# A change to a kernel

A Trainium2 kernel in raw Bass. Each change is traced through the code before it is run; then its result is given, and at the end why.

## The inputs

From the reference program:

~~~python
D_MODEL = 1024
BATCH = 1
SEQ = 512
DEPTH = 1
NORM_EPS = 1e-6
N_MOD = 6
RW_HEADS = 8
RW_HEAD_DIM = 64
RW_WIDTH = RW_HEADS * RW_HEAD_DIM
RW_DECAY_LORA = 64
RW_AAA_LORA = 64
RW_GATE_LORA = 128
RW_GN_EPS = 64e-5
RW_COLS = 3 * RW_WIDTH + RW_DECAY_LORA + RW_AAA_LORA + RW_GATE_LORA
NSA_HEADS = 8
NSA_KV_GROUPS = 2
NSA_HPG = NSA_HEADS // NSA_KV_GROUPS
NSA_HEAD_DIM = 64
NSA_WIDTH = NSA_HEADS * NSA_HEAD_DIM
NSA_KV_WIDTH = NSA_KV_GROUPS * NSA_HEAD_DIM
NSA_N_BRANCH = 3
NSA_COLS = NSA_WIDTH + 6 * NSA_KV_WIDTH + NSA_N_BRANCH * NSA_HEADS
CMP_LEN = 32
CMP_STRIDE = 16
CMP_RATIO = CMP_LEN // CMP_STRIDE
CMP_HIDDEN = 256
SEL_BLK = 64
SEL_RATIO = SEL_BLK // CMP_STRIDE
SEL_TOPN = 16
WINDOW = 512
Q_BLK = 128
ROPE_THETA = 10000.0
MASK_NEG = -1e30
SEL_FORCE = 1e9
N_BRANCHES = 2
MERGE_COLS = N_BRANCHES * D_MODEL
IN_COLS = RW_COLS + NSA_COLS + MERGE_COLS
N_EXPERT_GROUPS = 4
EXPERTS_PER_GROUP = 8
N_EXPERTS = N_EXPERT_GROUPS * EXPERTS_PER_GROUP
~~~

The reference program's inputs, by name, type and shape:

~~~text
x: float32 [1, 512, 1024]
c: float32 [1, 1024]
w_ada: float32 [1, 1024, 6144]
b_ada: float32 [1, 6144]
norm_mix_g: float32 [1, 1024]
w_in: float32 [1, 1024, 5144]
rwkv_mu: float32 [1, 1792]
rwkv_w0: float32 [1, 512]
rwkv_w2: float32 [1, 64, 512]
rwkv_a0: float32 [1, 512]
rwkv_a2: float32 [1, 64, 512]
rwkv_g2: float32 [1, 128, 512]
rwkv_kk: float32 [1, 512]
rwkv_ka: float32 [1, 512]
rwkv_rk: float32 [1, 8, 64]
rwkv_ln_w: float32 [1, 512]
rwkv_ln_b: float32 [1, 512]
cmp_pe_k: float32 [1, 32, 64]
cmp_w1_k: float32 [1, 2048, 256]
cmp_w2_k: float32 [1, 256, 64]
cmp_pe_v: float32 [1, 32, 64]
cmp_w1_v: float32 [1, 2048, 256]
cmp_w2_v: float32 [1, 256, 64]
p_rwkv: float32 [1, 512, 1024]
p_nsa: float32 [1, 512, 1024]
w_out: float32 [1, 1024, 1024]
norm_ffn_g: float32 [1, 1024]
w_router_grp: float32 [1, 1024, 4]
b_router_grp: float32 [1, 4]
w_router_exp: float32 [1, 1024, 32]
b_router_exp: float32 [1, 32]
moe_w_gate: float32 [1, 32, 1024, 512]
moe_w_up: float32 [1, 32, 1024, 512]
moe_w_down: float32 [1, 32, 512, 1024]
norm_final_g: float32 [1024]
~~~

## The kernel

This version passes the check below. Parts that the changes do not touch are left out, as marked.

~~~python
from contextlib import ExitStack
import numpy as np
import concourse.bass as bass
from concourse import mybir
P = 128
D = 1024
T = 512
NT = T // P
KD = D // P
RW = 512
HEADS = 8
HD = 64
# ... lines 13 to 66 left out
    seen = np.concatenate([end, [T]])[None, :] <= np.arange(T)[:, None]
# ... lines 68 to 79 left out
    at, cols, n, common = {}, [], 0, 0
    for k in sorted(parts, key=late):
        at[k] = (n, n + parts[k].shape[1])
# ... lines 83 to 127 left out
def build(nc, A, out):
    consts_np, at, NC = constants()
# ... lines 130 to 141 left out
    with ExitStack() as top:
# ... lines 143 to 970 left out
        csum = alloc(stage2, "csum", [P, 2, NT * CT])
        gseen = alloc(stage2, "gseen", [P, 2, NT, CT])
        causal_bf = alloc(stage2, "causal_bf", [P, P], BF16)
        ident_bf = alloc(stage2, "ident_bf", [P, P], BF16)
        ynT = ring_slot(0)[:, 0:CT * T].rearrange("p (j t) -> p j t", j=CT)
        (a_bf, a_qT, a_q, a_kT, a_k, a_sc, a_dve, a_cad, a_csub, a_cex, a_cp, a_cT, a_cTe, a_S, a_mx, a_ex, a_rc, a_scl, a_TR,
         a_evD, a_evA, a_PV, a_o, a_oe) = (
            sem(f"a_{n}") for n in ("bf qT q kT k sc dve cad csub cex cp cT cTe S mx ex rc scl TR "
                                    "evD evA PV o oe").split())
        a_col = sem("a_col")
        items = [(j, i, b) for j in range(CT) for i in (3, 0, 2, 1) for b in range(2)]
        NI = len(items)
        GI = NI // CT
        LAG = 3
        def rows_of(t):
            return P * (items[t][1] + 1)
        with nc.Block() as block:
            @block.sync
            def _(sp):
                load_units(sp, index["w1v"] + 1, index["wo0"])
                sp.wait_ge(s_xst, 16 * 2 * P // SUB)
                sp.dma_start(mod_dram, mod[0:1, 3:5, :]).then_inc(a_col, 16)
                sp.wait_ge(a_col, 16)
                sp.dma_start(mcol[:, :, :], mod_dram[0].rearrange("s (p k) -> p s k", k=KD)).then_inc(a_col, 16)
                sp.wait_ge(a_col, 32)
            @block.gpsimd
            def _(pool):
                for t in range(NI):
                    j, i, _ = items[t]
                    pool.wait_ge(a_rc, t + 1)
                    pool.wait_ge(a_ex, t + 1)
                    for g in range(2):
                        h3 = 3 * (4 * g + j) + 1 + items[t][2]
                        p_ = prob[t % 4][:, g, 0:rows_of(t)]
                        ins = pool.tensor_scalar(p_, p_, gate[:, i, h3:h3 + 1], rsum[:, t % 4, g:g + 1], ALU.mult, ALU.mult)
                    ins.then_inc(a_scl, 1)
            @block.vector
            def _(dve):
                link = Chain(dve, a_dve)
                dve.tensor_copy(causal_bf[:, :], C("causal")).then_inc(a_bf, 1)
                dve.tensor_copy(ident_bf[:, :], C("ident")).then_inc(a_bf, 1)
                for g in range(2):
                    gt = gate[:, :, :].rearrange("p i (h b) -> p i h b", b=3)[:, :, 4 * g:4 * g + 4, 0]
                    link(dve.tensor_tensor(gseen[:, g, :, :], gt, C("cseen").unsqueeze(2).to_broadcast([P, NT, CT]), ALU.mult))
                for b in range(2):
                    dve.wait_ge(a_kT, b + 1)
                    dve.tensor_copy(kT[:, b, :], ps[:, 4 + b, :]).then_inc(a_k, 1)
                def cells(g):
                    return pcs[:, g, :].rearrange("p (i j n) -> p i j n", i=NT, j=CT)
                def rows(g):
                    return pcs[:, g, :].rearrange("p (m n) -> p m n", n=32)
                def compressed(step):
                    for g in range(2):
                        if step == 0:
                            dve.wait_ge(a_sc, 1)
                            mask = C("cmask").rearrange("p (i n) -> p i n", i=NT).unsqueeze(2).to_broadcast([P, NT, CT, 32])
                            link(dve.tensor_tensor(cells(g), ps[:, 6 + g, :].rearrange("p (i j n) -> p i j n", i=NT, j=CT),
                                                   mask, ALU.add))
                            dve.sem_inc(a_cad, 1)
                        elif step == 1:
                            link(dve.tensor_reduce(cmx[:, g, :], rows(g), AX, ALU.max))
                        elif step == 2:
                            dve.tensor_tensor(rows(g), rows(g), cmx[:, g, :].unsqueeze(2).to_broadcast([P, NT * CT, 32]),
                                              ALU.subtract).then_inc(a_csub, 1)
                        elif step == 3:
                            dve.wait_ge(a_cex, g + 1)
                            link(dve.tensor_reduce(csum[:, g, :], rows(g), AX, ALU.add))
                            link(dve.reciprocal(csum[:, g, :], csum[:, g, :]))
                            link(dve.tensor_tensor(csum[:, g, :], csum[:, g, :],
                                                   gseen[:, g, :, :].rearrange("p i j -> p (i j)"), ALU.mult))
                        elif step == 4:
                            dve.tensor_tensor(rows(g), rows(g), csum[:, g, :].unsqueeze(2).to_broadcast([P, NT * CT, 32]),
                                              ALU.mult).then_inc(a_cp, 1)
                for t in range(NI + LAG):
                    if t < NI:
                        dve.wait_ge(a_S, t + 1)
                        if t >= 4:
                            dve.wait_ge(a_ex, t - 3)
                        dve.tensor_reduce(mx[:, t % 4, :], ps[:, 2 * (t % 2):2 * (t % 2) + 2, 0:rows_of(t)], AX, ALU.max,
                                          negate=True).then_inc(a_mx, 1)
# ... lines 1051 to 1064 stand in the diff
                    act.wait_ge(a_qT, i + 1)
                    act.activation(qT[:, :, P * i:P * i + P], ps[:, i, :].rearrange("p (j t) -> p j t", j=CT),
                                   ACT.Copy, scale=HD ** -0.5).then_inc(a_q, 1)
                for t in range(NI + LAG + 2):
                    if t == 8:
                        act.wait_ge(a_cT, 1)
                        act.activation(pcT[:, :, :], ps[:, 4:6, :], ACT.Copy).then_inc(a_cTe, 1)
                    e = t - LAG
                    if 0 <= e < NI and e % 2 == 1:
                        act.wait_ge(a_TR, e + 1)
                        if e >= 2:
                            act.wait_ge(a_PV, e - 1)
                        act.activation(probT[e % 2][:, :, 0:rows_of(e)], ps[:, 4:6, 0:rows_of(e)], ACT.Copy).then_inc(a_evA, 1)
                    if t < NI:
                        act.wait_ge(a_mx, t + 1)
                        if t >= 4:
                            act.wait_ge(a_TR, t - 3)
                        n = rows_of(t)
                        for g in range(2):
                            ins = act.activation(prob[t % 4][:, g, 0:n], ps[:, 2 * (t % 2) + g, 0:n], ACT.Exp,
                                                 bias=mx[:, t % 4, g:g + 1], accum_out=rsum[:, t % 4, g:g + 1])
                        ins.then_inc(a_ex, 1)
                    if t == 4:
                        for g in range(2):
                            act.wait_ge(a_csub, g + 1)
                            act.activation(pcs[:, g, :], pcs[:, g, :], ACT.Exp).then_inc(a_cex, 1)
                    o = (t - LAG - 1) // GI - 1
                    if o >= 0 and (t - LAG - 1) % GI == 0:
                        act.wait_ge(a_o, o + 1)
                        act.activation(ynT[:, o, :], ps[:, 6 + o % 2, :], ACT.Copy).then_inc(a_oe, 1)
            @block.tensor
            def _(pe):
                ident = C("ident")
                for i in range(NT):
                    for j in range(CT):
                        ins = pe.transpose(ps[:, i, P * j:P * j + P], q[:, i, P * j:P * j + P], ident)
                    ins.then_inc(a_qT, 1)
                for b in range(2):
                    for i in range(NT):
                        ins = pe.transpose(ps[:, 4 + b, P * i:P * i + P], kv[:, i, 256 * b:256 * b + P], ident)
                    ins.then_inc(a_kT, 1)
                def compressed_scores():
                    for i in range(NT):
                        for j in range(CT):
                            for g in range(2):
                                r = slice(HD * g, HD * g + HD)
                                m = CT * i + j
                                ins = pe.matmul(ps[:, 6 + g, 32 * m:32 * m + 32], qT[r, j, P * i:P * i + P], kcT[r, :],
                                                start=True, stop=True)
                    ins.then_inc(a_sc, 1)
                pe.wait_ge(a_q, NT)
                pe.wait_ge(a_k, 2)
                pe.wait_ge(a_bf, 2)
                def scores(t):
                    j, i, b = items[t]
                    if t >= 2:
                        pe.wait_ge(a_ex, t - 1)
                    for g in range(2):
                        r = slice(HD * g, HD * g + HD)
                        pe.matmul(ps[:, 2 * (t % 2) + g, 0:rows_of(t)], qT[r, j, P * i:P * i + P], kT[r, b, 0:rows_of(t)],
                                  start=True, stop=False)
                    for g in range(2):
                        ins = pe.matmul(ps[:, 2 * (t % 2) + g, P * i:P * i + P], ident_bf[:, :], causal_bf[:, :], start=False,
                                        stop=True)
                    ins.then_inc(a_S, 1)
                def evicted(t):
                    pe.wait_ge((a_evD, a_evA)[t % 2], t // 2 + 1)
                def turned(t):
                    pe.wait_ge(a_scl, t + 1)
                    if t:
                        evicted(t - 1)
                    for g in range(2):
                        for k in range(items[t][1] + 1):
                            ins = pe.transpose(ps[:, 4 + g, P * k:P * k + P], prob[t % 4][:, g, P * k:P * k + P], ident)
                    ins.then_inc(a_TR, 1)
                def weighted(t):
                    j, i, b = items[t]
                    evicted(t)
                    first, last = t % GI == 0, t % GI == GI - 1
                    if first:
# ... lines 1145 to 1191 left out
        q_ld, q_yc, q_sq, q_v, q_s, q_yb, q_done, q_g, q_fin = (
# ... lines 1193 to 1201 left out
        def norm_step(dve, link, i, step):
            m_ = hm[:, i, :].rearrange("p (c b) -> p c b", b=2)
            y4 = y[:, i, :, :].rearrange("p c (b d) -> p c b d", b=2)
            if step == 0:
# ... lines 1206 to 1211 left out
            elif step == 1:
# ... lines 1213 to 1215 left out
            elif step == 2:
# ... lines 1217 to 1220 left out
            elif step == 3:
                dve.wait_ge(q_ld, 48)
                link(dve.tensor_tensor(yc, yc, lnw[:, :], ALU.mult))
            else:
                dve.wait_ge(q_yb, i + 1)
                dve.tensor_tensor(yr(i), by_tile(yc), by_tile(yb[:, :]), ALU.add).then_inc(q_done, 1)
        def norm_square(act, i):
            act.wait_ge(q_yc, i + 1)
            act.activation(ysq, yc, ACT.Square).then_inc(q_sq, 1)
        def norm_root(act, i):
            act.wait_ge(q_v, i + 1)
            act.activation(hs_[:, i, :], hv[:, i, :], ACT.Sqrt).then_inc(q_s, 1)
        def norm_bonus(pool, link, i):
            pool.wait_ge(q_ld, 48)
            if i:
                pool.wait_ge(q_done, i)
            link(pool.tensor_tensor(by_head(yb[:, :]), by_head(vt[:, i, :]),
                                    bonus[:, i, :].unsqueeze(2).to_broadcast([P, HEADS, HD]), ALU.mult))
            pool.tensor_tensor(yb[:, :], yb[:, :], lnb[:, :], ALU.add).then_inc(q_yb, 1)
        chunk = top.enter_context(ExitStack())
        y = rT.rearrange("p c (i t) -> p i c t", i=NT)
        gb = [alloc(chunk, f"gb{q_}", [P, 2, 4, 2, P]) for q_ in range(2)]
        gk = [alloc(chunk, f"gk{q_}", [P, 2, 4, 2, P]) for q_ in range(2)]
        xf = [alloc(chunk, f"xf{q_}", [P, 2, 4, P]) for q_ in range(2)]
        xm, t1 = ([alloc(chunk, f"{n}{q_}", [P, 2, 4, HD]) for q_ in range(2)] for n in ("xm", "t1"))
        xd, xdT = (alloc(chunk, n, [P, NT, 2, CT, SUB]) for n in ("xd", "xdT"))
        kb = alloc(chunk, "kb", [P, 2, RW])
        state = alloc(chunk, "state", [P, CT, HD])
        wsb, usb = (alloc(chunk, n, [P, HEADS, HD])[:, :, :] for n in ("wsb", "usb"))
        g_gr, g_ge, g_xd, g_x0, g_diag, g_t1, g_t1D, g_t1A, g_x1, g_x1D, g_x1A = (
            sem(f"g_{n}") for n in "gr ge xd x0 diag t1 t1D t1A x1 x1D x1A".split())
        g_ng, g_ne = sem("g_ng"), sem("g_ne")
        g_t2, g_t2e, g_x2, g_x2e = (sem(f"g_{n}") for n in "t2 t2e x2 x2e".split())
        g_kb, g_kbe, g_w, g_we, g_u, g_ue, g_y, g_ye, g_s, g_se, g_dve, g_pool = (
            sem(f"g_{n}") for n in "kb kbe w we u ue y ye s se dve pool".split())
        halves = (slice(0, HD), slice(HD, P))
        def sub(n):
            return slice(SUB * n, SUB * n + SUB)
        def b_load(c, m, p_):
            return 16 * (c // 2) + 4 * (c % 2) + 2 * m + p_
        def k_load(c, m, p_):
            return b_load(c, m, p_) + 8
        def k_bank(m, p_):
            return (6, 0)[m] + p_
        def b_bank(c, m, p_):
            if c < 2:
                return 4 * c + 2 * m + p_
            return (0, 1)[p_] if (c, m) == (3, 0) else (3, 7)[p_]
        def nsa_product(pe, n, bank):
            i, j = n // 2, n % 2
            for k in range(4):
                ins = pe.matmul(ps[:, bank, :], ynT[:, k, P * i:P * i + P], slot("p_nsa", 4, D)[:, k, 512 * j:512 * j + 512],
                                start=(k == 0), stop=(k == 3))
            return ins
        def nsa_kept(n):
            return ring_slot(0)[:, CT * T + 512 * (n - 2):CT * T + 512 * (n - 2) + 512]
        def wide8(bank, n=HD):
            return ps[:, bank, 0:8 * n].rearrange("p (b j t) -> p b j t", b=2, j=4)
        with nc.Block() as block:
            @block.sync
            def _(sp):
                for m, d_ in enumerate((xd, xdT)):
                    sp.dma_start(d_[:, :, :, :, :].rearrange("p c b j t -> p (c b j t)"), inv_dram[m]).then_inc(g_xd, 16)
                sp.dma_start(lnw[:, :], A["rwkv_ln_w"][0].partition_broadcast(P)).then_inc(q_ld, 16)
                sp.dma_start(lnb[:, :], A["rwkv_ln_b"][0].partition_broadcast(P)).then_inc(q_ld, 16)
                sp.dma_start(g2[:, :], A["rwkv_g2"][0]).then_inc(q_ld, 16)
                sp.wait_ge(q_ld, 48)
                sp.wait_ge(g_xd, 32)
            @block.gpsimd
            def _(pool):
                link = Chain(pool, g_pool)
                for q_ in range(2):
                    pool.memset(xm[q_][halves[0], :, :, :], 0.0).then_inc(g_x0, 1)
                for q_ in range(2):
                    pool.memset(xf[q_][:, :, :, :], 0.0).then_inc(g_x0, 1)
                pool.wait_ge(g_x0, 4)
                pool.wait_ge(g_xd, 32)
                def diagonals(c):
                    q_ = c % 2
                    if c >= 2:
                        pool.wait_ge(g_t2, q_ + 1)
                        pool.wait_ge(g_u, q_ + 1)
                    for n in range(2):
                        pool.tensor_copy(xm[q_][sub(n), :, :, sub(n)], xd[sub(n), c, :, :, :]).then_inc(g_diag, 1)
# ... lines 1305 to 1313 stand in the diff
            def _(dve):
                link = Chain(dve, g_dve)
                a_ = at["incl"][0]
                mask = cst[:, a_:a_ + 2 * P].unsqueeze(1).to_broadcast([P, 2, 2 * P])
                def gram_out(dst, load, bank, m, p_):
                    dve.wait_ge(g_gr, load + 1)
                    dve.tensor_tensor(dst[:, p_, 2 * m:2 * m + 2, :, :].rearrange("p j a t -> p j (a t)"),
                                      ps[:, bank, :].rearrange("p (j n) -> p j n", j=2), mask, ALU.mult).then_inc(g_ge, 1)
                def b_out(c, m):
                    for p_ in range(2):
                        gram_out(gb[c % 2], b_load(c, m, p_), b_bank(c, m, p_), m, p_)
                def k_out(c, m):
                    for p_ in range(2):
                        gram_out(gk[c % 2], k_load(c, m, p_), k_bank(m, p_), m, p_)
                def low_rows(k, q_):
                    dve.wait_ge(g_t1, 2 * k + q_ + 1)
                    dve.tensor_copy(t1[q_][sub(1), :, :, 0:SUB], wide8(2 + q_, SUB)[sub(1), :, :, :]).then_inc(g_t1D, 1)
                def low_block(k, q_):
                    dve.wait_ge(g_x1, 2 * k + q_ + 1)
                    dve.wait_ge(g_x0, 4)
                    dve.tensor_copy(xm[q_][sub(1), :, :, 0:SUB], wide8(4 + q_, SUB)[sub(1), :, :, :]).then_inc(g_x1D, 1)
                def normed(i, step):
                    if step == 0:
                        dve.wait_ge(g_ye, 2 * (i + 1))
                    norm_step(dve, link, i, step)
                def w_out(c):
                    dve.wait_ge(g_w, c + 1)
                    for p_ in range(2):
                        link(dve.tensor_copy(wsb.rearrange("p (j b) d -> p b j d", b=2)[:, p_, :, :],
                                             ps[:, 0 + p_, 0:256].rearrange("p (j d) -> p j d", j=4)))
                    dve.sem_inc(g_we, 1)
                def state_out(c):
                    dve.wait_ge(g_s, c + 1)
                    for p_ in range(2):
                        r0 = HD * p_
                        new = ps[r0:r0 + HD, 6, :].rearrange("p (c n) -> p c n", c=CT)[:, :, r0:r0 + HD]
                        st = state[r0:r0 + HD, :, :]
                        if c:
                            link(dve.tensor_tensor(st, st, new, ALU.add))
                            new = st
                        link(dve.tensor_tensor(st, new, carry[r0:r0 + HD, :, c:c + 1].to_broadcast([HD, CT, HD]),
                                               ALU.mult))
                    dve.sem_inc(g_se, 1)
                for c in range(2):
# ... lines 1358 to 1380 stand in the diff
                    if k:
                        normed(1, 2)
                        normed(1, 3)
                        normed(1, 4)
                    state_out(2 * k)
                    w_out(2 * k + 1)
                    if k == 0:
                        dve.wait_ge(g_y, 1)
                        b_out(2, 0)
                        state_out(1)
                        b_out(2, 1)
# ... lines 1392 to 1398 stand in the diff
                    dve.wait_ge(q_g, i + 1)
                    dve.tensor_tensor(yr(i), yr(i), by_tile(ps[:, i, :]), ALU.mult).then_inc(q_fin, 1)
                for step in range(5):
                    normed(2, step)
                normed(NT - 1, 0)
                gated(0)
                normed(NT - 1, 1)
                gated(1)
                normed(NT - 1, 2)
                gated(2)
                normed(NT - 1, 3)
                normed(NT - 1, 4)
                gated(NT - 1)
            @block.scalar
            def _(act):
                for k in range(2):
                    for q_ in range(2):
                        n = 2 * k + q_
                        act.wait_ge(g_ng, n + 1)
                        act.activation(nsa_kept(n + 2), ps[:, (0, 1, 6, 0)[n], :], ACT.Copy).then_inc(g_ne, 1)
# ... lines 1419 to 1438 stand in the diff
                            act.activation(kb[:, m, :], ps[:, 6 + m, :], ACT.Copy).then_inc(g_kbe, 1)
                        act.wait_ge(g_u, c + 1)
                        act.activation(usb, ps[:, 2, :].rearrange("p (h d) -> p h d", h=HEADS), ACT.Copy).then_inc(g_ue, 1)
                        if c == NT - 1:
                            norm_square(act, 2)
                            norm_root(act, 2)
                        act.wait_ge(g_y, c + 1)
                        for p_ in range(2):
                            act.activation(y[:, c, :, HD * p_:HD * p_ + HD],
                                           ps[:, 4 + p_, 0:256].rearrange("p (j d) -> p j d", j=4), ACT.Copy)\
                                .then_inc(g_ye, 1)
                        if c == 1:
                            norm_square(act, 0)
                            norm_root(act, 0)
                norm_square(act, NT - 1)
                norm_root(act, NT - 1)
                for n in range(NT):
                    act.wait_ge(m_yT, n + 1)
                    act.activation(yrT[:, :, P * n:P * n + P], ps[:, n, :].rearrange("p (j t) -> p j t", j=4), ACT.Copy)\
                        .then_inc(m_yTe, 1)
            @block.tensor
            def _(pe):
                ident = C("ident")
                ar = zrT[:, :, :].rearrange("p t (c n) -> p t c n", c=NT)
                def gram(c, of, m, banks):
                    for j in range(2):
                        ct = 2 * m + j
                        for p_ in range(2):
                            r = halves[p_]
                            src = bt[r, ct, P * c:P * c + P] if of == "b" else zrT[r, 4 + ct, P * c:P * c + P]
                            ins = pe.matmul(ps[:, banks[p_], 256 * j:256 * j + 256], src, ar[r, ct:ct + 9:8, c, :],
                                            start=True, stop=True)
                            if j:
                                ins.then_inc(g_gr, 1)
                def b_gram(c, m):
                    gram(c, "b", m, [b_bank(c, m, p_) for p_ in range(2)])
                def low_product(k, q_):
                    c = 2 * k + q_
                    pe.wait_ge(g_ge, b_load(c, 1, 1) + 1)
                    pe.wait_ge(g_xd, 32)
                    for b_ in range(2):
                        for j in range(4):
                            o = SUB * (4 * b_ + j)
                            for n in (0, 2):
                                ins = pe.matmul(ps[sub(n + 1), 2 + q_, o:o + SUB], gb[q_][sub(n), b_, j, 1, sub(n + 1)],
                                                xd[sub(n), c, b_, j, :], start=True, stop=True)
                    ins.then_inc(g_t1, 1)
                def low_blocks(k, q_):
                    c = 2 * k + q_
                    pe.wait_ge(g_t1D, c + 1)
                    pe.wait_ge(g_t1A, c + 1)
                    for b_ in range(2):
                        for j in range(4):
                            o = SUB * (4 * b_ + j)
                            pe.matmul(ps[sub(1), 4 + q_, o:o + SUB], xdT[sub(1), c, b_, j, :], t1[q_][sub(1), b_, j, 0:SUB],
                                      start=True, stop=True)
                            for n in (0, 2):
                                ins = pe.matmul(ps[sub(n), 4 + q_, o:o + SUB], t1[q_][sub(n + 1), b_, j, 0:SUB],
                                                xdT[sub(n + 1), c, b_, j, :], start=True, stop=True)
                    ins.then_inc(g_x1, 1)
                def half_product(k, q_):
                    pe.wait_ge(g_x1D, 2 * k + q_ + 1)
                    pe.wait_ge(g_diag, 6 * (2 * k + q_) + 2)
                    for b_ in range(2):
                        for j in range(4):
                            o = HD * (4 * b_ + j)
                            ins = pe.matmul(ps[halves[1], 2 + q_, o:o + HD], gb[q_][halves[0], b_, j, 1, HD:P],
                                            xm[q_][halves[0], b_, j, :], start=True, stop=True)
                    ins.then_inc(g_t2, 1)
                def half_block(k, q_):
                    pe.wait_ge(g_t2e, 2 * k + q_ + 1)
                    pe.wait_ge(g_x1A, 2 * (2 * k + q_) + 2)
                    pe.wait_ge(g_diag, 6 * (2 * k + q_) + 6)
                    for b_ in range(2):
                        for j in range(4):
                            o = HD * (4 * b_ + j)
                            ins = pe.matmul(ps[halves[0], 4 + q_, o:o + HD], t1[q_][halves[1], b_, j, :],
                                            xf[q_][halves[1], b_, j, HD:P], start=True, stop=True)
                    ins.then_inc(g_x2, 1)
                def k_gram(c, m):
# ... lines 1519 to 1783 left out
        with nc.Block() as block:
# ... lines 1785 to 1954 left out
            def _(dve):
# ... lines 1956 to 2180 left out
                def normed(i):
                    dve.wait_ge(f_rt, i + 1)
                    f_link(dve.reciprocal(frt[:, i:i + 1], frt[:, i:i + 1]))
                    dve.scalar_tensor_tensor(ya[2 * i], h[:, i, :], frt[:, i:i + 1], gf, ALU.mult, ALU.mult)\
                        .then_inc(f_o, 1)
# ... lines 2186 to 2189 left out
                for i in range(2, NT):
                    normed(i - 2)
                    whole(i)
                normed(NT - 2)
                normed(NT - 1)
# ... lines 2195 to 2424 left out
~~~

## The check

Each version is built for the chip and then run in the instruction-level simulator with its race detector on. The run must end, and the outputs must be finite and agree with the reference within bounds. A version can fail by a data race, a semaphore race, a deadlock, NaN or inf, wrong values, a read of memory that it has not written, or a refusal by the build. The simulator fills memory that was never written with NaN and refuses most reads of bytes that still belong to an earlier tile.

## Change 1, to the kernel above

~~~diff
--- before.py
+++ after.py
@@ -1051,14 +1051,14 @@
                     if 1 <= t <= NI:
                         dve.wait_ge(a_ex, t)
                         dve.reciprocal(rsum[:, (t - 1) % 4, :], rsum[:, (t - 1) % 4, :]).then_inc(a_rc, 1)
-                    if 2 <= t < 7:
-                        compressed(t - 2)
                     e = t - LAG
                     if e >= 0 and e % 2 == 0:
                         dve.wait_ge(a_TR, e + 1)
                         if e >= 2:
                             dve.wait_ge(a_PV, e - 1)
                         dve.tensor_copy(probT[e % 2][:, :, 0:rows_of(e)], ps[:, 4:6, 0:rows_of(e)]).then_inc(a_evD, 1)
+                    if 2 <= t < 7:
+                        compressed(t - 2)
             @block.scalar
             def _(act):
                 for i in range(NT):
@@ -1305,9 +1305,12 @@
                     for n in range(4):
                         pool.tensor_copy(xf[q_][sub(n), :, :, sub(n)], xdT[sub(n), c, :, :, :]).then_inc(g_diag, 1)
                 for c in range(NT):
+                    if c == 2:
+                        pool.wait_ge(g_diag, 12)
+                        norm_bonus(pool, link, 0)
+                        pool.wait_ge(q_yb, 1)
                     diagonals(c)
                 pool.wait_ge(g_diag, 6 * NT)
-                norm_bonus(pool, link, 0)
                 for i in range(1, NT):
                     norm_bonus(pool, link, i)
             @block.vector
@@ -1358,23 +1361,20 @@
                     for m in range(2):
                         b_out(c, m)
                 for k in range(2):
-                    for q_ in range(2):
-                        low_rows(k, q_)
+                    low_rows(k, 0)
                     if k:
-                        normed(0, 3)
-                        normed(0, 4)
+                        normed(1, 0)
+                    low_rows(k, 1)
+                    if k:
+                        normed(1, 1)
                     for q_ in range(2):
                         low_block(k, q_)
                     k_out(2 * k, 0)
-                    if k:
-                        normed(1, 0)
                     for q_ in range(2):
                         dve.wait_ge(g_t2, 2 * k + q_ + 1)
                         r = halves[1]
                         dve.tensor_copy(t1[q_][r, :, :, :], wide8(2 + q_)[r, :, :, :]).then_inc(g_t2e, 1)
                     k_out(2 * k, 1)
-                    if k:
-                        normed(1, 1)
                     k_out(2 * k + 1, 0)
                     k_out(2 * k + 1, 1)
                     w_out(2 * k)
@@ -1392,7 +1392,7 @@
                         dve.wait_ge(g_y, 2)
                         b_out(3, 0)
                         b_out(3, 1)
-                        for step in range(3):
+                        for step in range(5):
                             normed(0, step)
                 def gated(i):
                     dve.wait_ge(q_done, i + 1)
@@ -1419,20 +1419,20 @@
                         act.wait_ge(g_t1, n + 1)
                         act.activation(t1[q_][sub(3), :, :, 0:SUB], wide8(2 + q_, SUB)[sub(3), :, :, :], ACT.Copy)\
                             .then_inc(g_t1A, 1)
+                        if k and q_ == 0:
+                            norm_square(act, 1)
+                    if k:
+                        norm_root(act, 1)
                     act.wait_ge(g_x0, 4)
                     for q_ in range(2):
                         act.wait_ge(g_x1, 2 * k + q_ + 1)
                         for n in (2, 0):
                             act.activation(xf[q_][sub(n), :, :, sub(n + 1)], wide8(4 + q_, SUB)[sub(n), :, :, :], ACT.Copy)\
                                 .then_inc(g_x1A, 1)
-                    if k:
-                        norm_square(act, 1)
                     for q_ in range(2):
                         act.wait_ge(g_x2, 2 * k + q_ + 1)
                         act.activation(xf[q_][halves[0], :, :, HD:P], wide8(4 + q_)[halves[0], :, :, :], ACT.Copy)\
                             .then_inc(g_x2e, 1)
-                    if k:
-                        norm_root(act, 1)
                     for c in (2 * k, 2 * k + 1):
                         for m in range(2):
                             act.wait_ge(g_kb, 2 * c + m + 1)
~~~

### Trace

1. Hunks in order.
 - Hunk 1 (vector, attention loop): `compressed(t - 2)` moves from before the `a_evD` eviction to after it. It touches pcs, cmx, csum, probT, banks 4 to 7, a_TR, a_PV, a_cex, a_evD.
 - Hunk 2 (gpsimd): `norm_bonus(pool, link, 0)` moves from after all diagonals to before `diagonals(2)`, with waits g_diag 12 and q_yb 1. It touches yb, vt, bonus, lnb.
 - Hunk 3 (vector, k = 1): `normed(1, 0)` goes after `low_rows(k, 0)`, `normed(1, 1)` after `low_rows(k, 1)`; `normed(0, 3)` and `normed(0, 4)` leave this place. It touches yc, ysq, y, the q_ semaphores.
 - Hunk 4 (vector, end of k = 0): `range(3)` becomes `range(5)` for tile 0.
 - Hunk 5 (scalar, k = 1): `norm_square(act, 1)` goes after the first t1 copy; `norm_root(act, 1)` goes after both t1 copies, before `g_x0`.

2. Hunk 1, by trips. t = 2: step 0, e = -1, no eviction. t = 3: step 1, e = 0. t = 4: step 2, e = 1 is odd. t = 5: step 3, e = 2. t = 6: step 4, e = 3 is odd. So only steps 1 and 3 change places with an eviction. Step 1 is a linked reduce of pcs into cmx; step 3 is linked work on csum after `dve.wait_ge(a_cex, g + 1)`. Neither increments anything but the Chain's own a_dve. a_cad, a_csub and a_cp come from steps 0, 2 and 4, whose trips have no eviction.

3. Can the eviction now wait for something that step 1 or 3 gives? At t = 3 it needs a_TR 1, which needs a_scl 1, hence a_rc 1 and a_ex 1. a_rc 1 is given at t = 1. At t = 5 it needs a_TR 3 and a_PV 1. a_TR 3 needs a_scl 3, hence a_rc 3 (given at t = 3), and `evicted(1)`, which is scalar's a_evA 1 at its trip 4, needing a_TR 2. a_PV 1 needs `evicted(0)`, given at t = 3. The rest of `weighted` is left out, but steps 1 and 3 offer no new cross-engine signal for it to wait on, and a_cp already came a trip after this eviction. Scalar's a_cex at trip 4 needs a_csub 2 from vector's t = 4, before the t = 5 eviction. No cycle.

4. Data in hunk 1: the eviction reads banks 4 and 5 and writes probT; steps 1 and 3 touch pcs, cmx, csum, gseen. These are separate names, and step 0, the bank 6 and 7 reader, keeps its place. Step 2 at t = 4 still follows the linked step 1. Closed.

5. Hunk 2, counts. `diagonals(c)` makes 2 + 4 = 6 increments, so after c = 0 and 1 g_diag reaches 12. Those two trips wait on nothing beyond g_x0 4 and g_xd 32, already met. `norm_bonus(0)` waits q_ld 48, three DMAs of 16; the i = 0 call has no q_done wait. The second op raises q_yb to 1, which the wait takes. `diagonals(2)` then needs g_t2 1 and g_u 1. Final g_diag is still 24 and matches `6 * NT`.

6. Does `norm_bonus(0)` read anything not yet written? It reads vt, bonus and lnb. lnb is covered by q_ld. The printed vector, scalar, gpsimd and sync parts of this block write neither vt nor bonus, so both come from before the block. The allocation of yb is left out; its printed writer is the pool and its printed reader is `normed(i, 4)`. Operands are SBUF on GpSimd, as before. The Trainium skill's GPSIMD page says consecutive Pool instructions are no barrier between the Q7 cores; the first op is linked, and both work on the same partitions, so the second reads what its own core wrote.

7. Pool delays PE: `half_product(1, 0)` needs g_diag 14. Pool reaches that after norm_bonus(0), which needs only loads, so no loop through vector arises.

8. Hunk 4. After `b_out(3, 1)` vector runs steps 0 to 4 of tile 0. Step 0 waits g_ye 2, given by scalar at c = 0. Scalar runs `norm_square(0)` and `norm_root(0)` at the end of c = 1, before its k = 1 work. Step 3 waits q_ld 48; step 4 waits q_yb 1, which pool now gives before waiting for g_t2 or g_u. Had the bonus stayed late, it would still have followed g_u 2 only; now it is earlier still. q_done rises to 1 here, and pool's norm_bonus(1) waits `q_done, i` = 1 before writing yb again. Step 4 writes `yr(0)`; y tile 0, a view of rT whose tile 0 columns scalar had already overwritten at c = 0, is only read. No raw rT value of that tile is lost anew.

9. Hunks 3 and 5 together, k = 1. Vector: low_rows(1,0) (g_t1 3), normed(1,0), low_rows(1,1) (g_t1 4), normed(1,1), low_block. Scalar: g_ng 3, copy, g_t1 3, t1A 3, norm_square(1) (q_yc 2), g_ng 4, copy, g_t1 4, t1A 4, norm_root(1) (q_v 2), then x1.
 normed(1,0) needs g_ye 4, given by scalar at c = 1 before its tile 0 square. Which step raises q_yc and q_v is in left-out lines. The names, and old norm_root(1) standing ahead of the kb copies, fit step 0 giving q_yc and step 1 taking q_sq and giving q_v.

10. Does this order lock? PE's low_product(1,1) waits g_ge `b_load(3, 1, 1) + 1` = 16 + 4 + 2 + 1 + 1 = 24, given at the end of k = 0. If PE also wants g_ne 3, t1A 3 or t1D 3 first, those precede the norm work on both engines. So g_t1 3 gives normed(1,0), q_yc 2, then the square; g_t1 4 gives low_rows(1,1), then normed(1,1), q_v 2, then the root. low_blocks wants t1D 4 and t1A 4, both issued before normed(1,1) and norm_root(1). Acyclic.

11. Is yc overwritten early? normed(0,4) reads yc; low_rows(1,0) and then normed(1,0) follow on vector. The skill calls the ScalarE/VectorE queues strict FIFO, but that alone is not completion. The PSUM and Vector pages add that the next op waits for the pipe to drain in the held case only. However the step 0 write of yc follows hm work through `link`, if its shape is as named, and the later direct sequence normed(2,4), normed(3,0) has less between than this one. The remaining doubt lies in left-out lines of step 0. Scalar's read of yc for tile 0 ended before q_sq 1, and ysq was read by tile 0's step 1 before q_yc 2.

12. normed(1,2) to (1,4) stay in place. q_yb 2 needs g_diag 24 and q_done 1; diagonals(3) needs g_t2 2 and g_u 2, both from k = 0. Later tiles are unchanged.

13. No fault found. The riskiest new access is vector's read of yb by normed(0,4) at the end of k = 0, closed by `dve.wait_ge(q_yb, i + 1)` with pool's bonus placed before diagonals(2). The residual risk is in left-out norm_step lines. Forecast: it should pass.

Verdict before the run: it passes the check (chance of passing: 88 in 100).

### Result

The version passed the check. It also gave the right result on a Trainium2 chip.

## Why change 1 passed

A near version failed with a data race:

~~~text
RaceCondition: Serialization hazard (Pool instruction with Q7 core 0 reading SBUF partitions 32-47 then Pool instruction with Q7 core 2 reading SBUF partitions 32-47): the earlier instruction is Pool instruction #161 and engine Pool is only synchronized with Pool instructions through #151 when the current instruction issues; two Q7 cores both reading, or both writing, the same 16 SBUF partitions at the same time can corrupt data and hang the Pool engine (seen on trn2 hardware). Make the Pool engine wait for the earlier instruction's completion before it issues the current one.
Earlier instruction:
[cut]
~~~

From that version to this one:

~~~diff
--- before.py
+++ after.py
@@ -1307,5 +1307,7 @@
                 for c in range(NT):
                     if c == 2:
+                        pool.wait_ge(g_diag, 12)
                         norm_bonus(pool, link, 0)
+                        pool.wait_ge(q_yb, 1)
                     diagonals(c)
                 pool.wait_ge(g_diag, 6 * NT)
~~~

The place most likely to break is the gpsimd queue, where `norm_bonus(pool, link, 0)` now stands between `diagonals(1)` and `diagonals(2)`. The copies in `diagonals` start at partitions `sub(n)`. The operands of `norm_bonus` start at partition 0 and span all `P` partitions, as `to_broadcast([P, HEADS, HD])` shows. Q7 cores are counted from an operand's start partition, so partitions 32-47 belong to core 0 in a copy on `sub(1)` (if SUB is 32, as the message's range suggests) and to core 2 in `norm_bonus`.

The near version's message names exactly this: core 0, then core 2, on partitions 32-47, with Pool synchronised only through #151 while the earlier instruction was #161. Likely the pair is a diagonal copy and the first `norm_bonus` op. `pool.wait_ge(g_diag, 12)` orders it: two trips of 2 + 4 copies, each with `then_inc(g_diag, 1)`.

`pool.wait_ge(q_yb, 1)` guards the other side, `norm_bonus` before the copies of `diagonals(2)`. The single message does not show that side failing alone; not run. Before the change, `pool.wait_ge(g_diag, 6 * NT)` did the first job, and no diagonals followed.

The rule comes from the message: Pool must wait for the earlier instruction's completion. The GPSIMD page states that consecutive Pool instructions are no barrier between cores.

The trace in hindsight. The forecast was right. Step 5 recounts correctly the 12 and the `q_yb` wait, but as deadlock checks; the trace never asked why those waits exist. Step 6 cites the no-barrier rule yet applies it only inside `norm_bonus`, not between it and `diagonals`, the pair the near version's run names. Step 13 ranks the `yb` read as riskiest, which misses that pair.

Step 8 is false: "it would still have followed g_u 2 only". With the old placement after the loop, pool also needed g_t2 2 and `pool.wait_ge(g_diag, 6 * NT)`, 24.

Step 11 names the PSUM page as a source for the held case; of the two pages it names, only the Vector page speaks of it.

Steps 3, 9 and 11 rested on left-out lines of `weighted` and `norm_step`; the clean run settles those doubts for the simulator's check. The chip gave the right result in the run reported.

To carry over. When a Pool instruction is moved between Pool instructions whose operands start at other partitions, check for a completion wait on both sides, because the Q7 cores are counted from each operand's start partition.
